# A change to a kernel

A Trainium2 kernel in Tile. Each change is traced through the code before it is run; then its result is given, and at the end why.

## The inputs

From the reference program:

~~~python
D_MODEL = 1024
BATCH = 1
SEQ = 2048
DEPTH = 1
D_INNER = D_MODEL
HEAD_DIM = 64
N_HEADS = D_INNER // HEAD_DIM
N_MIXERS = 2
GRID_W = 64
NA_ROWS = 8
NA_COLS = 16
NA_QBLOCK = 16
NA_KBLOCK = NA_QBLOCK + NA_COLS
DIL_PAIRS = ((128, 1), (512, 4), (2048, 16))
N_DIL_GROUPS = len(DIL_PAIRS)
RMS_EPS = 1e-6
NEG_INF = -1e30
kernel_name = "hybrid_natten_dilated_encoder"
_drawn_inputs = setup_inputs
def setup_inputs(seed: int = 0) -> dict:
    key = jax.random.key(seed)
    ks = jax.random.split(key, 10)
    f32 = jnp.float32
    n_in_a = 4 * D_INNER
    n_in_b = (3 * N_DIL_GROUPS + 1) * D_INNER
    return {
        "x": jax.random.normal(ks[0], (BATCH, SEQ, D_MODEL), f32),
        "norm_0": 1.0 + 0.02 * jax.random.normal(ks[1], (D_MODEL,), f32),
        "w_in_0": jax.random.normal(ks[2], (D_MODEL, n_in_a), f32) * D_MODEL ** -0.5,
        "rpb_0": 0.02 * jax.random.normal(ks[3], (N_HEADS, 2 * NA_ROWS - 1, 2 * NA_COLS - 1), f32),
        "w_out_0": jax.random.normal(ks[4], (D_INNER, D_MODEL), f32) * D_INNER ** -0.5,
        "norm_1": 1.0 + 0.02 * jax.random.normal(ks[5], (D_MODEL,), f32),
        "w_in_1": jax.random.normal(ks[6], (D_MODEL, n_in_b), f32) * D_MODEL ** -0.5,
        "w_out_1": jax.random.normal(ks[7], (D_INNER, D_MODEL), f32) * D_INNER ** -0.5,
        "norm_f": 1.0 + 0.02 * jax.random.normal(ks[8], (D_MODEL,), f32),
    }
def setup_inputs(seed=0):
    import zlib
    import numpy as np
    out = dict(_drawn_inputs(seed))
    spreads = {}
    factors = {'norm_0': 8.0, 'rpb_0': 24.106, 'norm_f': 8.985}
    for name, (base, spread) in spreads.items():
        noise = np.random.default_rng([zlib.crc32(name.encode()), seed]).standard_normal(out[name].shape)
        drawn = base * np.exp(spread * noise) if base else spread * noise
        out[name] = __import__('jax').numpy.asarray(drawn.astype(out[name].dtype))
    for name, factor in factors.items():
        out[name] = (out[name] * factor).astype(out[name].dtype)
    return out
~~~

## The kernel

This version passes the check below. Parts that the changes do not touch are left out, as marked.

~~~python
from contextlib import ExitStack
from types import SimpleNamespace
import numpy as np
import concourse.bass as bass
import concourse.tile as tile
from concourse import mybir
from concourse._compat import with_exitstack
from concourse.masks import make_identity
F32 = mybir.dt.float32
F32R = mybir.dt.float32r
BF16 = mybir.dt.bfloat16
I32 = mybir.dt.int32
AF = mybir.ActivationFunctionType
OP = mybir.AluOpType
PSUM = bass.MemoryType.PSUM
DRAM = bass.MemoryType.DRAM
S, D, H, HD = 2048, 1024, 16, 64
ROWS, GW, KH, KW = 32, 64, 8, 16
NK = D // 128
NU = 4 * D // 256
NP = H // 2
EPS = 1e-6
ROOT = (0.703952253, 2.38924456)
ROOT_K = 2 * (2 * ROOT[0]) ** 2
# ... lines 25 to 31 stand in the diff
WIDE = 23
FIRST = [0, 0, 1, 2, 3, 4, 5, 6]
TABLE_AT = {"mid": 0, "top": 1012, "end": 1748}
KINDS = {"q": 0, "k": 4, "v": 8, "g": 12}
def bias_tables(rpb):
    out = []
    for q0, k0, n in TABLES.values():
        for quad in range(2):
            got = []
            for g in range(4 * quad, 4 * quad + 4):
                qr, col, c, kr = np.ogrid[q0:q0 + 4, :8, :WIDE, k0:k0 + n]
                qc, kc = g * 8 + col, 8 * FIRST[g] + c
                rs = np.clip(qr - KH // 2, 0, ROWS - KH)
                cs = np.clip(qc - KW // 2, 0, GW - KW)
                ok = (kr >= rs) & (kr < rs + KH) & (kc >= cs) & (kc < cs + KW)
                b = rpb[:, np.clip(kr - qr + KH - 1, 0, 2 * KH - 2), np.clip(kc - qc + KW - 1, 0, 2 * KW - 2)]
                got.append(np.where(ok, b, np.float32(NEG)).reshape(NP, 2, 32, -1))
            out.append(np.concatenate(got, axis=2).transpose(0, 2, 1, 3).reshape(NP, 128, -1))
    return np.concatenate(out, axis=2)
@with_exitstack
def build(ctx, tc, x, xr, xt, wg, bias, w_out, n0, nf, out):
    nc = tc.nc
    ctx.enter_context(tc.manual_schedule())
    dram = ctx.enter_context(tc.tile_pool(name="dram", bufs=1, space=DRAM))
    qd = [dram.tile([128, S], F32, name=f"qd{p}") for p in range(NP)]
# ... lines 57 to 63 stand in the diff
    wod = {f: dram.tile([128, 4, 2, 512], F32, name=f"wod{f}") for f in ("T1", "T2", "T3", "T4")}
    def pool(name, bufs):
        p = ctx.enter_context(tc.tile_pool(name=name, bufs=bufs))
        return lambda shape, dt, nm: p.tile(shape, dt, name=nm, tag=name)
    one = ctx.enter_context(tc.tile_pool(name="one", bufs=1))
    xs = pool("xs", 32)
    wp = pool("wp", 8)
    raw = pool("raw", 6)
    kp = pool("kp", 1)
    qp = pool("qp", 2)
    vp = pool("vp", 2)
    vhalf = []
    def vh(shape, dt, nm):
        if not vhalf:
            t = vp([128, 1024], dt, nm)
            vhalf.extend((t[:, :512], t[:, 512:]))
        return vhalf.pop(0)
    khalf = []
    def kh(shape, dt, nm):
        if not khalf:
            t = kp([128, 2048], dt, nm)
            khalf.extend((t[:, :512], t[:, 1024:1536]))
        return khalf.pop(0)
    sp = pool("sp", 2)
    xp = pool("xp", 8)
    mkp = pool("mkp", 1)
    pt = pool("pt", 1)
# ... lines 91 to 96 left out
    ev = pool("ev", 8)
# ... lines 98 to 100 left out
    def bank(n, name):
        return banks.tile([128, n], F32, name=name, tag="bank")
    z = ev([128, 512], BF16, "z")
    nc.vector.memset(z, 0.0)
    zp = bank(512, "zp")
    for _ in range(8):
        nc.tensor.matmul(zp, z[:, :128], z, start=True, stop=True)
    ident = one.tile([128, 128], F32, name="ident")
    make_identity(nc, ident)
# ... lines 110 to 130 left out
    def load_item(it):
        kind, a, b = it
        t = raws[it] = raw([128, 512], F32, "raw")
# ... lines 134 to 140 left out
    def use_item(it):
        kind, a, b = it
# ... lines 143 to 147 left out
        elif kind == "w":
            u, ph = a
            if KINDS["v"] <= u < KINDS["g"]:
                t = t.rearrange("p (k c) -> p k c", c=256)
                a = u // 2 * 2, ph
# ... lines 153 to 155 left out
                s = slice(u % 2 * 256, u % 2 * 256 + 256)
# ... lines 157 to 168 left out
    def square(t, half, tile_):
# ... lines 170 to 172 left out
        i = 2 * (t % 4) + half
# ... lines 174 to 183 left out
    def diagonal(c, home=ev, late=False):
        dg = home([128, 512], F32, "dg")
        for i in range(4):
            to, f = dg[:, i * 128:(i + 1) * 128], rt[:, 4 * c + i:4 * c + i + 1]
            if late:
                nc.scalar.activation(to, ident, AF.Copy, scale=f)
            else:
                nc.vector.tensor_scalar(to, ident, f, None, op0=OP.mult)
# ... lines 192 to 195 left out
        if home is not ev:
            return residue
        residue()
    def spread_rstd(c):
        p = bank(512, "prb")
# ... lines 201 to 215 left out
    units_two = [(k, j) for j in range(3) for k in "kqg"]
# ... lines 217 to 219 left out
    for n, (k, j, ph, c) in enumerate(halves):
        for u in units(k, j):
            last_use["w", (u, ph)] = n
# ... lines 223 to 225 left out
    for n, (k, j, ph, c) in enumerate(halves):
        a = (KINDS[k] + j, ph)
        wi = [("w", (u, ph), b) for b in range(4) for u in units(k, j)] if a not in seen else []
# ... lines 229 to 238 left out
    state = dict(used=0, loaded=0, half=-1, done_halves=0, event=0.0)
    def may_use(it):
        kind, a, b = it
        d = state["done_halves"]
        if kind == "w":
# ... lines 244 to 246 left out
            return sum(1 + (KINDS["v"] <= t[0] < KINDS["g"]) for t in live | {tiles_(a, b)}) <= 8
        if kind == "x":
            return sum(last_use["x", i] >= d for i in {i[2] for i in items[:state["used"]] if i[0] == "x"} - {b}) < 2
# ... lines 250 to 279 left out
    def store(key, lag, f):
        n = len(later)
        while n and later[n - 1][0] > clock[0] + lag:
            n -= 1
        later.insert(n, (clock[0] + lag, key, f))
# ... lines 285 to 290 left out
        assert all(k in written for k in keys), keys
# ... lines 292 to 296 left out
    def evac(kind, hp, c, p, then):
        tmp = ev([128, 512], F32, "tmp")
        nc.vector.tensor_tensor(lay(kind, tmp), of(kind, p), lay(kind, rb[c]), OP.mult)
        then.append(lambda: give(kind, hp, c, tmp))
    def give(kind, hp, c, t, bank_=False):
        while sum(e[1][0] in "kqg" for e in later) > 1:
            later.pop(0)[2]()
        s = slice(c * 512, c * 512 + 512)
        written.add((kind, hp, c))
        to, at = (lambda o: lay(kind, o), of(kind, t)) if bank_ else (lambda o: o, t)
        if kind == "g":
            sg = ev([128, 512], F32, "sg")
            nc.scalar.activation(to(sg), at, AF.Tanh, scale=0.5)
            nc.vector.scalar_tensor_tensor(to(sg), to(sg), 1.0, at, op0=OP.add, op1=OP.mult)
            store(("g", hp, c), 12, lambda: nc.sync.dma_start(sgd[hp][:, s], sg))
            return
        if bank_:
            t = ev([128, 512], F32, kind)
            nc.scalar.activation(to(t), at, AF.Copy, scale=HD ** -0.5 if kind == "q" else 1.0)
        elif kind == "q":
            nc.scalar.activation(t, t, AF.Copy, scale=HD ** -0.5)
        store((kind, hp, c), 12, lambda: nc.sync.dma_start((qd if kind == "q" else kd)[hp][:, s], t))
    def group(w, a, c, n):
        p = bank(512, "pp")
        for k in range(NK):
# ... lines 322 to 324 left out
            cols = slice(k % 4 * 128, k % 4 * 128 + 128)
# ... lines 326 to 336 left out
    def evac_v(u, t, p):
        v = ev([128, 512], F32, "v")
# ... lines 339 to 341 left out
        store(("v", u, t), 8, lambda: nc.sync.dma_start(dst, v.rearrange("p (h d) -> p h d", h=4)))
# ... lines 343 to 346 left out
    def seven_products(us, c0, X1, also):
        seq = [(n, P) for n in range(len(us)) for P in order7]
        last = len(us) - 1
        A, F, B, U = {}, {}, {}, {}
        made, held = [0], []
        def load_w(n, f, home=raw):
            A[n, f] = home([128, 512], F32, "raw")
            k, j = us[n]
            b = 512 * quarter[f]
            nc.sync.dma_start(A[n, f], wg[KINDS[k] + j, :, b:b + 512])
        def form(n, P):
            src = A[n, uses[P][0]]
# ... lines 359 to 361 left out
        def sum_(n, f):
            a, b, o = {"S1": ("A21", "A22", OP.add), "S2": ("S1", "A11", OP.subtract),
                       "S3": ("A11", "A21", OP.subtract), "S4": ("A12", "S2", OP.subtract)}[f]
            A[n, f] = xp([128, 512], F32, "s") if f in ("S1", "S2") else A[n, {"S3": "A21", "S4": "A12"}[f]]
            nc.vector.tensor_tensor(A[n, f], A[n, a], A[n, b], o)
        def product(n, P):
            if P in (1, 6, 5):
                B[n, P] = bank(512, "pp")
# ... lines 370 to 372 left out
            for k in range(4):
                c = slice(k * 128, k * 128 + 128)
# ... lines 375 to 387 left out
        def out_(n, a, c, P, u, then):
            kind, j = us[n]
            tmp = ev([128, 512], F32, "tmp")
# ... lines 391 to 394 left out
            if c0 == 0 and c == 1 and held is not None:
                held.append(lambda: (scale(), give(kind, 2 * j + a, c, tmp)))
                return
            scale()
            then.append(lambda: give(kind, 2 * j + a, c, tmp))
# ... lines 400 to 417 left out
        def after(n, P, then):
# ... lines 419 to 423 left out
            elif P == 2:
                if c0 == 0:
                    evac(kind, 2 * j, c0, B[n, 2], then)
                else:
                    then.append(lambda kind=kind, j=j, p=B[n, 2]: give(kind, 2 * j, c0, p, True))
# ... lines 429 to 448 left out
        parts = SimpleNamespace(load=load_w, form=form, sum=sum_, product=product, keep=keep, after=after, scale_held=scale_held, B=B)
# ... lines 450 to 453 left out
    def load_x(c0, f, k, to, cols=slice(0, 512)):
# ... lines 455 to 466 left out
    def load_v0(u, a, b, t=None, cols=slice(0, 512), by=nc.sync):
        key = u, a, b
        if key not in VR:
            VR[key] = t or raw([128, 512], F32, "raw")
        o = 512 * b
        by.dma_start(VR[key][:, cols], wg[KINDS["v"] + 2 * u + a, :, o + cols.start:o + cols.stop])
    def split_v(u, a, b, ks=(0, 1), by=None, fresh=True):
# ... lines 474 to 476 left out
        s, k = slice(a * 256, a * 256 + 256), slice(ks[0], ks[-1] + 1)
# ... lines 478 to 494 left out
    def load_s(q, *js):
        for j in js:
            if q in vsp:
# ... lines 498 to 502 left out
                continue
            VR[q, j] = t = raw([128, 512], F32, "raw")
# ... lines 505 to 512 left out
    def part_of_values(p, X, P, i):
        o = slice(i * 128, i * 128 + 128)
        for k in range(4):
            x, w = X[uses[P][1]][k], [a[:, k % 2] for a in W[w_of[P][k // 2]]]
# ... lines 517 to 520 left out
    def stage_one():
# ... lines 522 to 524 left out
        spot = mkp([128, 3, 512], F32, "spot")
# ... lines 526 to 530 left out
        slots = {"T1": [(xs, 512)] * 8, "T2": [(mp, 512)] * 8, "T3": [(sp, 512)] * 2 + sixth,
                 "T4": [(mp, 512)] * 2 + [(qp, 512)] * 2 + [(vh, 512)] * 4}
# ... lines 533 to 535 left out
        def split(f, t, ks, scale=None):
            for k in ks:
                if f[0] == "T":
                    X1.setdefault(f, []).append(tuple(place_of(a) for a in slots[f][2 * k:2 * k + 2]))
# ... lines 540 to 551 left out
        def value_rows(j):
            spot = mkp([128, 3, 512], F32, "vs")
# ... lines 554 to 559 left out
        def value_sum(j, f):
# ... lines 561 to 564 left out
            if f in vsd:
                store(("vs", f, j), 3, lambda: nc.sync.dma_start(vsd[f][j], s))
        def value_split(j, f):
            h, l = ev([128, 512], F32R, "vsh"), ev([128, 512], F32R, "vsl")
            split_to(h, l, VS[f], None)
            for i, s in enumerate((h, l)):
                store(("vs", f, j, i), 5, lambda i=i, s=s: nc.sync.dma_start(vsp[f][j, i], s.bitcast(F32)))
# ... lines 572 to 590 left out
        def on(i, f, *a):
            todo.setdefault(i, []).append((f, a))
# ... lines 593 to 605 left out
        def first_values(k, ts=(0, 1, 2, 3)):
            x = X1["B%d1" % (k // 4 + 1)][k % 4]
            h, l = W[0, k // 2][0][:, k % 2], W[0, k // 2][1][:, k % 2]
            for m, (a, b) in enumerate(((x[0], h), (x[0], l), (x[1], h))):
                for t in ts:
                    if k == 0 and m == 0:
                        ps[t] = bank(512, "pv")
# ... lines 613 to 629 left out
        parts_ = slice(0, 256), slice(256, 512)
# ... lines 631 to 647 left out
        for k in range(4):
            if k == 0:
# ... lines 650 to 656 left out
                continue
# ... lines 658 to 677 left out
        for t in range(4):
            u = ev([128, 512], F32, "u1v")
# ... lines 680 to 692 left out
        load_rows(1, range(4), ev)
# ... lines 694 to 722 left out
        for n in range(2):
            for f in ("S1", "S2"):
                seven.sum(n, f)
# ... lines 726 to 728 left out
        for n in range(2):
            seven.sum(n, "S3")
# ... lines 731 to 745 left out
        load_rows(1, range(4, 8), ev)
# ... lines 747 to 751 left out
        on(14, seven.sum, 0, "S4")
        on(14, first_out, 2)
        on(14, stats, 1)
        on(16, seven.sum, 1, "S4")
        on(16, first_out, 3)
        on(16, diagonal, 1, ev, True)
        on(18, spread_rstd, 1)
        on(23, seven.scale_held)
        def ask_pair(a):
            spot = mkp([128, 3, 512], F32, "raw")
            for i, f in enumerate(("A21", "A22", "A11")):
                seven.load(a, f, lambda *_: spot[:, i])
        for a in (2, 4):
# ... lines 765 to 771 left out
            for i, n, f in ((4, a, "S1"), (4, a, "S2"), (5, b, "S1"), (5, b, "S2"), (6, a, "S3"), (7, b, "S3"), (8, a, "S4"), (9, b, "S4")):
                on(d[i], seven.sum, n, f)
        for n in range(E, len(us)):
# ... lines 775 to 779 left out
            for i, f in zip(d[2:], ("S1", "S2", "S3", "S4")):
                on(b + i, seven.sum, n, f)
# ... lines 782 to 801 left out
        def load_next(f):
            if f == "x11":
                spot2 = mkp([128, 3, 512], F32, "spot")
# ... lines 805 to 812 left out
        def split2(f, x, *ks):
            for k in ks:
                X2.setdefault(f, []).append((xs([128, 512], F32R, "h"), xs([128, 512], F32R, "l")))
# ... lines 816 to 818 left out
        on(N - 6, diagonal, 2, ev, True)
# ... lines 820 to 824 left out
        on(N - 1, diagonal, 3, ev, True)
# ... lines 826 to 829 left out
        def give_v(u, t, p, add):
            v = ev([128, 512], F32, "v")
# ... lines 832 to 835 left out
            store(("v", u, t), 8, lambda: nc.sync.dma_start(dst, v.rearrange("p (h d) -> p h d", h=4)))
        def late_value(P, i):
            if P in (6, 5):
                VB[P, i] = bank(512, "pv")
# ... lines 840 to 843 left out
            if P in (6, 7):
                U = U2 if P == 6 else U3
                U[i] = (ev if P == 6 else xp)([128, 512], F32, "u%d" % P)
# ... lines 847 to 879 left out
    def stage_two():
# ... lines 881 to 885 left out
        slots = {"T2": [(mp, 512)] * 8,
                 "T3": [(sp, 512)] * 2 + sixth[:5] + [(qp, 512)],
                 "T4": [(vh, 512)] * 4 + [(mp, 512)] * 2 + [sixth[5], (lp, 512)]}
        OW = {}
        def out_rows(k):
            def g():
                if k % 2:
                    spot = mkp([128, 3, 512], F32, "ow")
# ... lines 894 to 908 left out
        def out_split(k, f):
            def g():
                o = OW[{"T1": "B11", "T3": "B12", "T2": "B22", "T4": "B21"}[f]]
                h, l = ev([128, 512], F32R, "oh"), ev([128, 512], F32R, "ol")
                split_to(h, l, o, None)
                for i, s in enumerate((h, l)):
                    store(("ow", f, k, i), 5, lambda i=i, s=s: nc.sync.dma_start(wod[f][:, k, i], s.bitcast(F32)))
# ... lines 916 to 924 left out
        def also(n, i):
            if (n, i) in sums_at:
                sums_at[n, i]()
            if n == 0:
                if i == 0:
                    load_ahead()
                elif i == 1:
                    for f in load_bias(*order[0]):
# ... lines 933 to 937 left out
                if i == 3:
                    load_k(*order[0])()
                    load_q(*order[0])()
        ahead, run, _ = seven_products(units_two, 2, X2, also)
        U1, U2, U3, B = {}, {}, {}, {}
        def half(to, ps, u):
            nc.vector.scalar_tensor_tensor(to, ps, 0.5, u, op0=OP.mult, op1=OP.add)
        def give_v(u, t, ps, add):
            v = ev([128, 512], F32, "v")
            half(v, ps, add)
            dst = vd[u].rearrange("h n d -> n h d")[t * 128:t * 128 + 128]
            written.add(("v", u, t))
            store(("v", u, t), 8, lambda: nc.sync.dma_start(dst, v.rearrange("p (h d) -> p h d", h=4)))
        def values_product(P, i):
            if P == 1 and i == 2:
                khalf.clear()
            if P in (1, 6, 5):
                B[P, i] = bank(512, "pv")
# ... lines 956 to 964 left out
            elif P == 6:
                U2[i] = ev([128, 512], F32, "u2")
                half(U2[i], ps, U1[i])
            elif P == 7:
                U3[i] = xp([128, 512], F32, "u3")
                half(U3[i], ps, U1[i])
# ... lines 971 to 994 left out
        def form(f, x, *ks):
            for k in ks:
# ... lines 997 to 1000 left out
                X2.setdefault(f, []).append((h, l))
# ... lines 1002 to 1024 left out
            (4, 0): [(split_s, "S4", 0, 1)],
            (4, 1): [(split_s, "S4", 2, 3), (ahead, -9, -1), (ahead, -8, -1)],
            (4, 2): [(ahead, -7, -1)],
            (4, 3): [(ahead, -6, -1)],
            (3, 0): [(ahead, -5)],
            (3, 1): [(ahead, -4)],
            (3, 2): [(ahead, -3)],
            (3, 3): [(ahead, -2), (ahead, -1)],
        }
        for P in (1, 2, 6, 7, 5, 4, 3):
            for i in range(4):
                values_product(P, i)
                for f, *a in plan[P, i]:
                    f(*a)
        X2["B12"] = X2["T1"]
        for k in range(4):
            hh[k, 2], hl[k, 2] = X2["B11"][k]
            hh[k, 3], hl[k, 3] = X2["B12"][k]
            hh[4 + k, 2], hl[4 + k, 2] = X2["B21"][k]
            hh[4 + k, 3], hl[4 + k, 3] = X2["B22"][k]
        run()
    def projections():
        for n, (kind, j, ph, c) in enumerate(halves):
            state["half"] = n
            w = (KINDS[kind] + j, ph)
            for a in range(2):
                if n == len(halves) - 5 and a == 0:
                    for k in range(RES_EARLY):
# ... lines 1053 to 1059 stand in the diff
                p = yield from group(w, a, c, n)
                state["event"] = clock[0]
                give(kind, 2 * j + a, c, p, True)
# ... lines 1063 to 1069 stand in the diff
    def load_k(p, T):
        r0, r1, more = PARTS[T]
        base = 12 * (T > 1)
        a, b = r0 * GW, r1 * GW + more
        must(*[("k", p, c) for c in range(a // 512, (b + 511) // 512)])
# ... lines 1075 to 1081 stand in the diff
            nc.sync.dma_start(t[:, a - base * GW:b - base * GW], kd[p][:, a:b])
        return keys
    def load_q(p, T):
        must(("q", p, T))
        def queries():
            QT[p, T] = qp([128, 512], F32, "q")
            nc.sync.dma_start(QT[p, T], qd[p][:, T * 512:T * 512 + 512])
        return queries
    def load_v(p, T):
        r0, r1 = FRAME[T], FRAME[T] + TALL
        must(*[("v", p // 4, t) for t in range(r0 // 2, (r1 + 1) // 2)])
        rows = vd[p // 4][p % 4].rearrange("(r c s) d -> c r s d", c=8, s=8)[:, r0:r1]
        VT[p, T] = t = vp([128, 1024], F32, "vt").rearrange("p (s d) -> p s d", s=8)
        nc.sync.dma_start(t[:8 * TALL], rows)
    def load_sg(p, T):
        must(("g", p, T))
        SG[p, T] = sp([128, 512], F32, "sgt")
# ... lines 1099 to 1112 stand in the diff
    X, PT, ST = {}, {}, {}
    def by_column(t, rows):
        return t[:, :WIDE * TALL].rearrange("p (c r) -> p c r", r=TALL)[:, :, rows[0]:rows[0] + rows[1]]
    held = [None, None]
    def make_x():
        for half in range(2):
            for quad in range(2):
                for s in range(2):
                    X[quad, half, s] = t = xp([128, 512], F32, f"x{s}")[:, :24 * TALL]
                    nc.gpsimd.memset(t, 0.0)
            held[half] = HALF_ROWS[order[0][1]][half]
    def clear_x(T):
        stale = []
        for half in range(2):
            (u0, n0), (u1, n1) = held[half], HALF_ROWS[T][half]
            held[half] = u1, n1
            stale += [(half, a, b - a) for a, b in ((u0, min(u0 + n0, u1)), (max(u0, u1 + n1), u0 + n0)) if a < b]
        for quad in range(2):
            for half, a, n in stale:
                for s in range(2):
                    nc.gpsimd.memset(by_column(X[quad, half, s], (a, n)), 0.0)
    def scores(i, between=None):
        p, T, quad = pairs[i]
        kt, qt = KT[p, T // 2], QT[p, T]
        both = [bank(512, f"s{s}") for s in range(2)]
        places = {}
        for half, (u, n) in enumerate(HALF_ROWS[T]):
            for s in range(2):
                places[half, s] = both[s][:, 256 * half:256 * half + WIDE * n]
            for h in range(4):
                g = 4 * quad + h
                for s in range(2):
                    a = slice(s * 64, s * 64 + 64)
                    o = (FRAME[T] + u - 12 * (T > 1)) * GW + 8 * FIRST[g]
                    nc.tensor.matmul(places[half, s][h * 32:h * 32 + 32], qt[a, g * 64 + half * 32:g * 64 + half * 32 + 32],
                                     kt[a, o:o + n * GW].rearrange("p (r c) -> p r c", c=GW)[:, :, :WIDE],
                                     start=True, stop=True, skip_group_check=True)
# ... lines 1150 to 1156 stand in the diff
                                               table[s].rearrange("p (c r) -> p c r", c=WIDE), -1.0, 1e38,
                                               OP.add, OP.min, st[:, o:o + 1])
            if between and half == 0:
                between()
            for s in range(2):
                o = 2 * half + s
                nc.scalar.activation(xs_[s], xs_[s], AF.Exp, bias=st[:, o:o + 1], scale=-1.0,
                                     accum_out=st[:, 4 + o:5 + o])
    def normalise(i, both=False, between=None):
        st = ST.pop(i)
        nc.vector.reciprocal(st[:, 8:12], st[:, 4:8])
        _, T, quad = pairs[i]
        for half in range(2):
            for s in range(2):
                o = 8 + 2 * half + s
                t = by_column(X[quad, half, s], HALF_ROWS[T][half])
                if both and half:
                    nc.vector.tensor_scalar(t, t, st[:, o:o + 1], None, op0=OP.mult)
                elif both and s:
                    nc.scalar.activation(t, t, AF.Copy, scale=st[:, o:o + 1])
                else:
                    nc.gpsimd.tensor_scalar(t, t, st[:, o:o + 1], 1.0, op0=OP.mult, op1=OP.mult)
        if between:
            between()
    def turns(m):
        p, T = order[m]
# ... lines 1183 to 1200 stand in the diff
                    nc.scalar.activation(o, i_, AF.Copy)
        if m + 1 < cycles:
            clear_x(order[m + 1][1])
    def values(m):
        p, T = order[m]
        k = 8 * TALL
        o = bank(512, "o")
        vt = VT[p, T]
        t = PT.pop(m)
        for strip in range(8):
            for g0, g1 in [(0, 2), (2, 3)] if strip == 1 else [(max(strip - 1, 0), min(strip + 2, 8))]:
                for s in range(2):
                    b = max(g0, 1) - strip + 1
                    at = t[:k, (3 * s + b) * 512 + g0 * 32:(3 * s + b) * 512 + g0 * 32 + 32]
                    moving = bass.AP(tensor=at.tensor, offset=at.offset,
                                     ap=[at.ap[0], [32 if g0 == 0 else 544, g1 - g0], [256, 2], [1, 32]])
                    nc.tensor.matmul(o[s * 64:s * 64 + 64, g0 * 64:g1 * 64], vt[:k, strip, s * 64:s * 64 + 64],
                                     moving, start=strip == 0, stop=strip == 7, skip_group_check=True)
        del VT[p, T]
# ... lines 1220 to 1226 stand in the diff
    late = {}
    def late_loads():
        for j in range(2):
            nc.sync.dma_start(accs[j], bass.AP(tensor=nf.tensor, offset=nf.offset + 512 * j,
                                               ap=[[0, 128], [1, 512]]))
            store(("nf", j), 36, lambda j=j: nc.scalar.activation(accs[j], accs[j], AF.Copy, scale=float(D) ** 0.5 * NF_SCALE))
        late["nf"] = accs
    RES, G, Y = {}, {}, {}
    tiles = S // 128
    def og_ready(n):
        T = n // 4
        return all(("og", p, T) in written and clock[0] - stored_at[p, T] >= 12 for p in range(NP))
    def load_og(n):
# ... lines 1240 to 1246 stand in the diff
    def split_og(n):
        t = G[n]
        state["event"] = clock[0]
        h, l = wp([128, NK, 128], F32R, "gh"), wp([128, NK, 128], F32R, "gl")
        for j in range(2):
            s = slice(4 * j, 4 * j + 4)
            nc.scalar.activation(h[:, s], t[:, s], AF.Copy)
            nc.vector.tensor_tensor(l[:, s], t[:, s], h[:, s].bitcast(F32), OP.subtract)
        G[n] = [(h[:, i], l[:, i]) for i in range(NK)]
    squared = [0]
    def add_rows(n, j, ps):
        xr = RES.pop((n, j))
        state["event"] = clock[0]
        if n not in Y:
            Y[n] = [None, None], tiny.tile([128, 8], F32, name="st3")
        y, st = (raw if j and n < 1 else ev)([128, 512], F32, "y"), Y[n][1]
        Y[n][0][j] = y
        if n == tiles - 1:
            cut = [slice(0, 256), slice(256, 512)] if j else [slice(0, 512)]
            for s in cut:
                nc.vector.tensor_tensor(y[:, s], ps[:, s], xr[:, s], OP.add)
            for k, s in enumerate(cut):
                to = st[:, (j if k == 0 else 5):(j if k == 0 else 5) + 1]
                nc.scalar.activation(xr[:, s], y[:, s], AF.Square, scale=0.5 ** 0.5, accum_out=to)
            if j == 0:
                nc.vector.tensor_scalar(st[:, 6:7], st[:, 0:1], 0.5 * D * EPS, None, op0=OP.add)
                nc.scalar.activation(st[:, 7:8], st[:, 6:7], AF.Sqrt)
            else:
                nc.vector.tensor_scalar(st[:, 7:8], st[:, 1:2], st[:, 6:7], None, op0=OP.add)
            w = ev([128, 512], F32, "yw")
            nc.vector.scalar_tensor_tensor(w, y, 0.5 ** 0.5 / NF_SCALE, late["nf"][j], op0=OP.mult, op1=OP.mult)
            Y[n][0][j] = w
            squared[0] += 1
            return
        nc.vector.tensor_tensor(y, ps, xr, OP.add)
        def square():
            nc.scalar.activation(xr, y, AF.Square, scale=0.5 ** 0.5, accum_out=st[:, j:j + 1])
            squared[0] += 1
            if n == tiles - 2:
                w = Y[n][0][j] = ev([128, 512], F32, "yw")
                nc.vector.scalar_tensor_tensor(w, y, 0.5 ** 0.5 / NF_SCALE, late["nf"][j], op0=OP.mult, op1=OP.mult)
        store(("y", n, j), 5, square)
    def finish(n):
        y, st = Y[n]
        h, r, a = st[:, 2:3], st[:, 3:4], st[:, 4:5]
        def root():
            if n == tiles - 1:
                nc.scalar.activation(h, st[:, 5:6], AF.Sqrt, bias=st[:, 7:8], scale=1.0)
                nc.vector.reciprocal(r, h)
                return
            if n >= PLAIN:
                nc.vector.tensor_scalar(h, st[:, 0:1], st[:, 1:2], 0.5 * D * EPS, op0=OP.add, op1=OP.add)
# ... lines 1299 to 1303 left out
            nc.vector.tensor_scalar(h, st[:, 0:1], st[:, 1:2], 0.5 * D * EPS, op0=OP.add, op1=OP.add)
# ... lines 1305 to 1311 left out
        def scale():
            if n >= tiles - 2:
                nc.scalar.activation(y[0], y[0], AF.Copy, scale=r)
                nc.vector.tensor_scalar(y[1], y[1], r, None, op0=OP.mult)
            else:
                for j in range(2):
                    nc.vector.scalar_tensor_tensor(y[j], y[j], r, late["nf"][j], op0=OP.mult, op1=OP.mult)
        def send():
            for j in range(2):
                (nc.scalar if n == tiles - 1 and j == 0 else nc.sync).dma_start(
                    out[n * 128:n * 128 + 128, 512 * j:512 * j + 512], y[j])
        if ended[0]:
            store(("y", n), 12 if n >= tiles - 2 else 13, root)
            store(("y", n), 12 if n == tiles - 2 else 25, scale)
            store(("y", n), 44, send)
        else:
            roots.append((clock[0] + 8, n, root, scale, send))
    roots, rooted = [], []
    ended = [False]
    def run_roots(most=99):
        while roots and most and (roots[0][0] <= clock[0] or ended[0]):
            most -= 1
            _, n, root, scale, send = roots.pop(0)
            root()
            rooted.append((n, scale, send))
    def run_scales():
        while rooted:
# ... lines 1339 to 1345 stand in the diff
    ready = dict(loaded=2, split=1, res=RES_EARLY)
    def rows_due():
        n = ready["split"]
        return (n < ready["loaded"] and "turn" in ready and place[n] <= ready["turn"] + 3 and now() - late["loaded_at"][n] >= 40 \
                and sum(1 if hasattr(g, "rearrange") else 2 for g in G.values()) <= 6)
    def split_rows():
        n = ready["split"]
        if rows_due():
            split_og(n)
            ready["split"] += 1
            return True
    def outputs():
        loaded_at = late["loaded_at"] = {0: -1e9, 1: -1e9}
        def more_rows():
            load_res(*turns_[ready["res"]])
            ready["res"] += 1
        def ahead(k, i=0):
            n = ready["loaded"]
            if n < PLAIN and place[n] <= k + 4 and og_ready(n):
                load_og(n)
                loaded_at[n] = now()
                ready["loaded"] += 1
            if ready["res"] < min(squared[0] + RES_BUFS, k + 3, len(turns_)):
                more_rows()
            n = ready["split"]
            ready["turn"] = k
            if ended[0] and n < ready["loaded"] and place[n] <= k + 2 and now() - loaded_at[n] >= 28:
                split_og(n)
                ready["split"] += 1
        for k, (n, j) in enumerate(turns_):
# ... lines 1376 to 1382 left out
            p = bank(512, "po")
# ... lines 1384 to 1402 left out
    PAIRS = [(n, n + 1) for n in range(PLAIN, tiles - 2, 2)] + [(tiles - 1, tiles - 2)]
    LEADERS = 3
    A, F, B, U, V = {}, {}, {}, {}, {}
    TF = {}
    plain_of = {"B11": (0, 0), "B21": (1, 0), "B22": (1, 1)}
    def land(where, homes):
        for (f, k, i), h in zip(where, homes):
            TF.setdefault(f, [[None, None] for _ in range(4)])[k][i] = h
            nc.sync.dma_start(h.bitcast(F32), wod[f][:, k, i])
    parts7 = [(f, k, i) for f in ("T3", "T1", "T4") for k in range(4) for i in range(2)]
    def land_first():
        spot = mkp([128, 3, 512], F32R, "t")
        land(parts7[:9], [spot[:, i] for i in range(3)] +
             [mp([128, 512], F32R, "t") for _ in range(4)] + [p([128, 512], F32R, "t") for p in (sp, lp)])
    def land_rest():
        khalf.clear()
        land(parts7[9:17], [kh([128, 512], F32R, "t") for _ in range(2)] + [mp([128, 512], F32R, "t") for _ in range(6)])
        for f in ("A21", "A22"):
            load_rows_of(0, f, vh)
    def land_T2():
        for f in ("A21", "A22"):
            load_rows_of(1, f, vh)
        for m in range(LEADERS):
            load_rest_of(m)
        land([("T2", k, i) for k in range(4) for i in range(2)], [a[k, 1] for k in range(4) for a in (woh, wol)])
        for f in ("A21", "A22"):
            load_rows_of(2, f, qp)
    def land_T4():
        land(parts7[17:], sixths() + [sp([128, 512], F32R, "t")])
    def load_rows_of(m, f, home=None):
        n, half = PAIRS[m][int(f[1]) - 1], int(f[2]) - 1
# ... lines 1434 to 1440 stand in the diff
        nc.scalar.activation(t[:, 0], src, AF.Copy)
        nc.vector.tensor_tensor(t[:, 1], src, t[:, 0].bitcast(F32), OP.subtract)
    def sum_rows(m, f):
        a, b, o = {"S1": ("A21", "A22", OP.add), "S2": ("S1", "A11", OP.subtract),
                   "S3": ("A11", "A21", OP.subtract), "S4": ("A12", "S2", OP.subtract)}[f]
        A[m, f] = xp([128, 512], F32, "s") if f in ("S1", "S2") else A[m, {"S3": "A21", "S4": "S2"}[f]]
        nc.vector.tensor_tensor(A[m, f], A[m, a], A[m, b], o)
    def load_rest_of(m):
        n = PAIRS[m][0]
        RES[n, 0] = rbp([128, 512], F32, "xr")
        nc.sync.dma_start(RES[n, 0], x[n * 128:n * 128 + 128, :512])
    def add_rest(n, j, to):
        nc.gpsimd.dma_start(to, x[n * 128:n * 128 + 128, 512 * j:512 * j + 512], accum_op=OP.add)
    def second_p1(m, src):
        V[m] = rbp([128, 512], F32, "xp1")
        nc.scalar.activation(V[m], src, AF.Copy)
        add_rest(PAIRS[m][1], 1, V[m])
    def rows_product(m, P):
        n0, n1 = PAIRS[m]
        if P in (1, 6, 5):
            B[m, P] = bank(512, "py")
            for Q in {1: (2,), 6: (7, 4), 5: (3,)}[P]:
                B[m, Q] = B[m, P]
        t = F.pop((m, P))
        f = uses[P][1]
        for k in range(4):
            c = slice(k * 128, k * 128 + 128)
# ... lines 1468 to 1495 left out
    def rows_by_seven():
# ... lines 1497 to 1505 left out
        def on(i, f, *a):
            todo.setdefault(i, []).append((f, a))
        for i, f in ((0, "S1"), (0, "S2"), (1, "S3"), (3, "S4")):
            on(i, sum_rows, 0, f)
        for i, f in ((2, "S1"), (2, "S2"), (3, "S3"), (4, "S4")):
            on(i, sum_rows, 1, f)
        for i, f in ((8, "S1"), (9, "S2"), (10, "S3"), (12, "S4")):
            on(i, sum_rows, 2, f)
        for m in range(E, len(PAIRS)):
            s = seq.index((m, 6)) - 1
            for d, f in ((-12, "A11"), (-10, "A21"), (-9, "A22"), (-7, "A12")) if m == E else \
                    ((-10, "A11"), (-10, "A21"), (-10, "A22"), (-8, "A12")):
                on(s + d, load_rows_of, m, f)
            for d, f in ((-6, "S1"), (-5, "S2"), (-3, "S3"), (-1, "S4")):
                on(s + d, sum_rows, m, f)
            on(s - 2, load_rest_of, m)
        for i, m in ((4, 0), (5, 1), (7, 2)):
            on(i, lambda m=m: second_p1(m, U[m, 1]))
        for i, s in enumerate(seq):
            if i >= 2 * E:
                on(i - LEAD, form_rows, *s)
        land_T4()
        for m in range(E):
            form_rows(m, 2)
        for i, (m, P) in enumerate(seq):
            rows_product(m, P)
            for d in sorted(todo):
                if d <= i:
# ... lines 1534 to 1547 stand in the diff
    alive = [True]
    def feed(n, calm=0):
        credit[0] += n
        while credit[0] > 0 or credit[0] > -calm_debt and clock[0] - state["event"] < calm:
            if alive[0]:
                got = next(fill, None)
                if got is None:
                    alive[0] = False
                    continue
            else:
                got = next(outs, None)
                if got is None:
                    due(max(credit[0], 0.0))
                    credit[0] = min(credit[0], 0.0)
                    return
            credit[0] -= got
            due(got)
    def later_loads(fs, lag, step):
        for k, f in enumerate(fs):
            store(("load",), lag + k * step, f)
    def all_loads():
        while any(e[1][0] == "load" for e in later):
            later.pop(0)[2]()
    def begin(m):
        all_loads()
        quiet[0] = False
        if m >= 1:
            later_loads([lambda: load_sg(*order[m - 1])], 1, 0)
        if m == cycles - 1:
            later_loads([land_first], 1.5, 0)
            later_loads([lambda f=f, i=i: load_rows_of(i, f) for i in ((2, 0, 1) if PLAIN <= 6 else (0, 1)) for f in ("A11", "A12")], 10, 0.5)
        if m == cycles:
            later_loads([land_rest], 4, 0)
        if m < cycles:
            later_loads([lambda: load_v(*order[m])], 4, 0)
        if m + 1 < cycles:
# ... lines 1584 to 1589 stand in the diff
    make_x()
    for m in range(cycles + 1):
        a = amount[m] - 8
        begin(m)
        feed(HEAD)
        if m:
            due_here = []
            quiet[0] = True
            if a < 12 and m > 8 and m % 2:
                normalise(2 * m - 1, True, lambda: due_here.append(split_rows() or consume(1, turn=True)))
            else:
                normalise(2 * m - 1, True)
            most, behind = 99 if a > 12 else 0 if rows_due() else 1, bool(rooted)
            run_scales()
            if not (behind or any(due_here)):
                run_roots(most)
            for k in range(3):
                if m == 1 and k == 2:
                    pass
                elif a > 12 or not any(due_here) and (k < 1 or k < 2 and m > 8 and m % 2 == 0):
                    got = split_rows()
                    due_here.append(got)
                    if not got:
                        consume(1, turn=True)
                    elif a < 12 and m % 2 == 0 and len(items) - state["used"] == 8:
                        feed(a * 0.2)
                        consume(1, turn=True)
                feed(a * 0.2 + (8 - HEAD if k == 0 else 0))
# ... lines 1618 to 1623 left out
        if m == cycles:
# ... lines 1625 to 1631 left out
        else:
            scores(2 * m)
            if m == 0:
                feed(first)
# ... lines 1636 to 1644 left out
    store(("roots",), 8, lambda: (run_roots(), run_scales()))
# ... lines 1646 to 1649 left out
def kernel(**inputs):
# ... lines 1651 to 1669 left out
    args = [nc.dram_tensor(f"in_{n}_dram", a.shape, mybir.dt.from_np(a.dtype), kind="ExternalInput").ap()
            for n, a in arrays.items()]
    args.append(nc.dram_tensor("out_0_dram", (S, D), F32, kind="ExternalOutput").ap())
# ... lines 1673 to 1677 left out
~~~

## The check

Each version is built for the chip and then run in the instruction-level simulator with its race detector on. The run must end, and the outputs must be finite and agree with the reference within bounds. A version can fail by a data race, a semaphore race, a deadlock, NaN or inf, wrong values, a read of memory that it has not written, or a refusal by the build. The simulator fills memory that was never written with NaN and refuses most reads of bytes that still belong to an earlier tile. Tile gives a tile its slot at its first write; tiles of one tag take their slots in the order in which the code first writes them, while other ready work may be reordered; a deadlock over slots is found when the kernel is built.

## Change 1, to the kernel above

~~~diff
--- before.py
+++ after.py
@@ -25,7 +25,8 @@
 NF_SCALE = -2 * ROOT[0] * 0.375 * ROOT_K ** 2
 NEG = -1e30
 RES_BUFS, RES_EARLY = 3, 1
-PLAIN = 4
+PLAIN = 2
+SHARED = 3
 FRAME, TALL = [0, 4, 12, 17], 15
 HALF_ROWS = [[(0, 8), (0, 11)], [(0, 11), (4, 11)], [(0, 11), (4, 11)], [(3, 11), (7, 8)]]
 TABLES = {"mid": (8, 4, 11), "top": (0, 0, 8), "end": (28, 24, 8)}
@@ -57,7 +58,7 @@
     kd = [dram.tile([128, S], F32, name=f"kd{p}") for p in range(NP)]
     sgd = [dram.tile([128, S], F32, name=f"sgd{p}") for p in range(NP)]
     vd = [dram.tile([4, S, 128], F32, name=f"vd{u}") for u in range(2)]
-    ogd = [dram.tile([128, 4, NP, 128], F32, name=f"ogd{T}") for T in range(4)]
+    ogd = [dram.tile([128, NP, 4, 128], F32, name=f"ogd{T}") for T in range(4)]
     vsd = {f: dram.tile([4, 128, 512], F32, name=f"vsd{f}") for f in ("S1", "S4")}
     vsp = {f: dram.tile([4, 2, 128, 512], F32, name=f"vsp{f}") for f in ("S2", "S3")}
     vu1 = dram.tile([4, 128, 512], F32, name="vu1")
@@ -1053,7 +1054,7 @@
                         load_res(*turns_[k])
                 if n == len(halves) - 1:
                     if a == 0:
-                        store(("ogl",), 20, lambda: (load_og(0), load_og(1)))
+                        store(("ogl",), 24, lambda: (load_og(0), load_og(1)))
                     else:
                         store(("og0",), 19, lambda: split_og(0))
                 consume(1)
@@ -1063,7 +1064,8 @@
             state["done_halves"] = n + 1
     KT, VT, QT, EM, SG = {}, {}, {}, {}, {}
     stored_at = {}
-    order = [(p, T) for p in range(NP) for T in (1, 0)] + [(p, T) for p in range(NP - 2) for T in (2, 3)]
+    order = [(p, T) for p in range(SHARED) for T in (1, 0, 2, 3)]
+    order += [(p, T) for p in range(SHARED, NP) for T in (1, 0)] + [(p, T) for p in range(SHARED, NP - 2) for T in (2, 3)]
     order += [(NP - 2, 2), (NP - 1, 2), (NP - 1, 3), (NP - 2, 3)]
     pairs = [(p, T, quad) for p, T in order for quad in range(2)]
     PARTS = {1: (4, 19, 8), 0: (0, 4, 0), 2: (12, 28, 0), 3: (28, 32, 0)}
@@ -1075,7 +1077,7 @@
         def keys():
             if T in (1, 2):
                 khalf.clear()
-                KT[p, T // 2] = (kp([128, 2048], F32, "kt") if p % 2 == 0 else mkp([128, 1536], F32, "kt"))[:, :1344]
+                KT[p, T // 2] = (mkp([128, 1536], F32, "kt") if len(KT) % 2 else kp([128, 2048], F32, "kt"))[:, :1344]
             t = KT[p, T // 2]
             if T == 2:
                 nc.gpsimd.memset(t[:, 1280:1288], 0.0)
@@ -1099,14 +1101,16 @@
         nc.sync.dma_start(SG[p, T], sgd[p][:, T * 512:T * 512 + 512])
     kinds_of = {0: ("top", "mid"), 1: ("mid", "mid"), 2: ("mid", "mid"), 3: ("mid", "end")}
     BRINGS = {0: "top", 1: "mid", 2: "mid", 3: "end"}
-    def load_bias(p, T):
+    def table_at(p, T, kind):
+        return p, 0 if p < SHARED else T // 2, kind
+    def load_bias(p, T, upto=2):
         fs = []
         kind = BRINGS[T]
         w = 2 * WIDE * TABLES[kind][2]
-        EM[p, T // 2, kind] = []
-        for quad in range(2):
+        got = EM.setdefault(table_at(p, T, kind), [])
+        for quad in range(len(got), upto):
             t = mp([128, 512], F32, "em")[:, :w]
-            EM[p, T // 2, kind].append([t[:, :w // 2], t[:, w // 2:]])
+            got.append([t[:, :w // 2], t[:, w // 2:]])
             o = TABLE_AT[kind] + quad * w
             fs.append(lambda t=t, o=o, w=w: nc.sync.dma_start(t, bias[p, :, o:o + w]))
         return fs
@@ -1150,7 +1154,7 @@
         ST[i] = st = tiny.tile([128, 12], F32, name="st")
         for half, (u, n) in enumerate(HALF_ROWS[T]):
             xs_ = [by_column(X[quad, half, s], HALF_ROWS[T][half]) for s in range(2)]
-            table = EM[p, T // 2, kinds_of[T][half]][quad]
+            table = EM[table_at(p, T, kinds_of[T][half])][quad]
             for s in range(2):
                 o = 2 * half + s
                 nc.vector.tensor_tensor_reduce(xs_[s], places[half, s].rearrange("p (r c) -> p c r", c=WIDE),
@@ -1183,18 +1187,21 @@
         k = 8 * TALL
         PT[m] = pt([128, 3072], F32, "pta")
         t = PT[m].rearrange("p (s b n c) -> p b s n c", s=2, b=3, c=64)
-        for b in range(3):
-            ph = [bank(512, f"ph{h}") for h in range(2)]
+        ph = {}
+        for b, quad in ((0, 0), (1, 0), (0, 1), (2, 0), (1, 1), (2, 1)):
+            if quad == 0:
+                ph[b] = [bank(512, f"ph{h}") for h in range(2)]
             at = (2 - b) * k
-            for quad in range(2):
-                for half in range(2):
-                    for s in range(2):
-                        for h in range(2):
-                            q = slice(64 * h, 64 * h + 64)
-                            o = s * 256 + half * 128 + quad * 64
-                            nc.tensor.transpose(ph[h][:k, o:o + 64], X[quad, half, s][q, at:at + k], ident[q, q])
+            for half in range(2):
+                for s in range(2):
+                    for h in range(2):
+                        q = slice(64 * h, 64 * h + 64)
+                        o = s * 256 + half * 128 + quad * 64
+                        nc.tensor.transpose(ph[b][h][:k, o:o + 64], X[quad, half, s][q, at:at + k], ident[q, q])
+            if quad == 0:
+                continue
             for h in range(2):
-                o, i_ = t[:k, b, :, h::2], ph[h][:k].rearrange("p (s n c) -> p s n c", s=2, c=64)
+                o, i_ = t[:k, b, :, h::2], ph[b][h][:k].rearrange("p (s n c) -> p s n c", s=2, c=64)
                 if h:
                     nc.vector.tensor_copy(o, i_)
                 else:
@@ -1220,7 +1227,7 @@
         og = ev([128, 512], F32, "og")
         nc.vector.tensor_tensor(og, o, SG.pop((p, T)), OP.mult)
         def keep():
-            nc.sync.dma_start(ogd[T][:, :, p], og.rearrange("p (i q) -> p i q", i=4))
+            nc.sync.dma_start(ogd[T][:, p], og.rearrange("p (i q) -> p i q", i=4))
             written.add(("og", p, T))
             stored_at[p, T] = clock[0]
         store(("og", p, T), 4, keep)
@@ -1240,7 +1247,7 @@
         T, i = divmod(n, 4)
         must(*[("og", p, T) for p in range(NP)])
         G[n] = t = wp([128, NK, 128], F32, "ograw")
-        nc.sync.dma_start(t, ogd[T][:, i])
+        nc.sync.dma_start(t, ogd[T][:, :, i])
     def load_res(n, j):
         RES[n, j] = rbp([128, 512], F32, "xr")
         nc.sync.dma_start(RES[n, j], x[n * 128:n * 128 + 128, 512 * j:512 * j + 512])
@@ -1339,7 +1346,7 @@
             n, scale, send = rooted.pop(0)
             scale()
             store(("y", n), 18, send)
-    turns_ = [(0, 0), (1, 0), (2, 0), (0, 1), (1, 1), (2, 1), (3, 0), (3, 1)]
+    turns_ = [(0, 0), (1, 0), (0, 1), (1, 1)]
     place = {}
     for k, (n, j) in enumerate(turns_):
         place.setdefault(n, k)
@@ -1434,7 +1441,7 @@
         T, i = divmod(n, 4)
         must(*[("og", p, T) for p in range(NP) if p // 4 == half])
         A[m, f] = (home or raw)([128, 512], F32, "raw")
-        nc.sync.dma_start(A[m, f].rearrange("p (k q) -> p k q", k=4), ogd[T][:, i, 4 * half:4 * half + 4])
+        nc.sync.dma_start(A[m, f].rearrange("p (k q) -> p k q", k=4), ogd[T][:, 4 * half:4 * half + 4, i])
     def form_rows(m, P):
         src = A[m, uses[P][0]]
         F[m, P] = t = wp([128, 2, 512], F32R, "f")
@@ -1534,14 +1541,15 @@
                     for f, a in sorted(todo.pop(d), key=lambda e: e[0] is form_rows):
                         f(*a)
     cycles = len(order)
-    dense, end_of_it = 13.5, 24
-    amount = [dense] * 25
+    dense, end_of_it = 10.0, 24
+    many = 23
+    amount = [dense] * many
     first = 16
     amount[0] -= first / 2
     amount[1] += first
     calm_debt = 3
     HEAD = 5
-    amount += [(96 * (12 - len(units_two)) + 48 * PLAIN - sum(amount) - first - end_of_it) / (cycles - 25)] * (cycles - 25) + [end_of_it - 6]
+    amount += [(96 * (12 - len(units_two)) + 48 * PLAIN - sum(amount) - first - end_of_it) / (cycles - many)] * (cycles - many) + [end_of_it - 6]
     fill = projections()
     outs = outputs()
     credit = [0.0]
@@ -1584,6 +1592,8 @@
             nx = order[m + 1]
             later_loads([load_q(*nx), load_k(*nx)], 7, 5)
             later_loads(load_bias(*nx), 3, 1.5)
+            if order[m][0] < SHARED and order[m][1] == 2:
+                later_loads(load_bias(*order[m + 2], 1), 6, 0)
     stage_one()
     stage_two()
     attending[0] = True
~~~

### Trace

1. Hunks in order.
 - `PLAIN` 4→2, new `SHARED = 3`.
 - `ogd` becomes [128, NP, 4, 128] (DRAM). Its writer in `keep` and its readers in `load_og` and `load_rows_of` are re-indexed.
 - The `ogl` lag goes 20→24.
 - `order` runs all four T for p = 0..2 first.
 - `KT` picks `kp` or `mkp` by `len(KT) % 2`.
 - `load_bias`/`table_at`: the "mid" table is shared for p < 3 (tag `mp`), and `scores` looks it up by `table_at`.
 - `turns`: PE transposes are reordered, with banks held in `ph[b]`.
 - `turns_` shrinks to four turns.
 - `dense` 13.5→10, `many = 23`, and `amount` changes.
 - `begin` gets one early bias load.

2. `ogd`. The write `ogd[T][:, p]` is [128, 4, 128], matching `og` viewed as "p i q". `load_og` reads `[:, :, i]`, giving [128, 8, 128] in order of p. `load_rows_of` reads `[:, 4*half:4*half+4, i]`, giving [128, 4, 128]. The same elements go under the same names, and the last dim stays contiguous over 128 elements. This closes.

3. `order` has 12 + 10 + 6 + 4 = 32 entries, so `cycles` is 32. `amount` has 23 + 9 + 1 = 33 entries, one per `range(cycles + 1)`.

4. `KT` slots. The right side is evaluated before insertion, and no printed line deletes from `KT`.
 - (0,1) gets `kp` at len 0, (0,2) gets `mkp`, (1,1) `kp`, (1,2) `mkp`, (2,1) `kp`, (2,2) `mkp`.
 - (3,1) `kp`, (4,1) `mkp`, (5,1) `kp`, (6,1) `mkp`, (7,1) `kp`, (3,2) `mkp`, (4,2) `kp`, (5,2) `mkp`, (6,2) `kp`, (7,2) `mkp`.
 - Middle trip: (3,2) is loaded at m=21. The previous `mkp` owner, (6,1), was last scored at m=19.
 - End: (6,2) and (7,2) are both live over m=28..30, in different pools. At m=31 `land_first` takes `mkp`, whose owner (7,·) was last scored at m=30.
 This closes.

5. Bias tables. For p=0, T=1 fills (0,0,"mid") with two quads, T=0 adds "top", T=2 finds `len(got)` = 2 and adds none, and T=3 adds "end". At m=2 the extra call loads quad 0 of (1,1); at m=3 `range(1, 2)` loads quad 1. Both are in place before `scores` at m=4. Live `mp` tiles at m=3 are mid 2 + end 2 + next mid 2 = 6. The earlier order also held 6 at (0,0): mid, top, next mid. For p ≥ 3 the key is (p, T//2, kind), as before. Closed.

6. `turns`. The sequence (0,0),(1,0),(0,1),(2,0),(1,1),(2,1) gives each b its quad 0 before quad 1, and the copy follows quad 1. At most four `ph` banks are live: b=0 and 1, then b=1 and 2 after b=0 is copied. Could b=2 wait on b=0 for ever? The b=0 copies follow (0,1) and precede (2,0) in the code and need only earlier transposes. The bank pool's size is left out. No cycle shows in the printed lines.

7. Are the projections ready? One unit of credit is one matmul: `96 * (12 - 9)` = 288 for projections and `48 * PLAIN` = 96 for outputs, so a turn of 8 k × 3 products is 24.
 - Credit before cycle m is 10m + 24 for 2 ≤ m ≤ 23; the old value was 13.5m + 24.
 - (7,1) keys are now loaded at m=19 with 214 (old: m=13 with 199.5).
 - The gate for (7,0) is now loaded at m=22 with 244 (old: m=16 with 240).
 Each such deadline comes with at least the old credit. Closed.

8. `ogl`. The last half's a = 0 starts near 288 − 48 = 240, so `load_og` comes near 264, in m=23 (which begins at 254). The last T=0 entry is (7,0) at m=21. Its `values` run in cycle 22 and its store has lag 4, so about 258. `split_og(0)` comes near 264 + 19 = 283. The order holds.

9. `turns_`/`PLAIN`. `place` has keys 0 and 1. `ahead` tests `n < PLAIN` before `place[n]`, and `rows_due` tests `n < ready["loaded"]` first, so no missing key is read. `PAIRS` becomes (2,3),(4,5),…,(12,13),(15,14), seven pairs. The leaders' A11/A12 tiles are rows 2, 4 and 6, T = 0 and 1, written long before. Closed for names.

10. Which pool holds the output rows, and when? `y, st = (raw if j and n < 1 else ev)(...)`: the tile for turn (0,1) comes from `raw`, and `raw = pool("raw", 6)`. Other late users of `raw` are in `begin(31)`: `load_rows_of(i, f)` for i in (2, 0, 1) and f in ("A11", "A12"), six tiles with no `home`, at lags 10 to 12.5. Six plus one is seven for six slots. Do the lifetimes overlap?

11. Old timing. (0,1) was the fourth turn, ending near 288 + 96 = 384. Credit through m=24 was 361.5, so `y` came about m=26. With `roots` at +8, `run_roots` and `run_scales` once per cycle, and the send at +18, it left near 425, in m=29, while the six loads came at m=31. There was no overlap.

12. New timing. (0,1) is the third turn and ends near 288 + 72 = 360. `sum(amount)` over 23 entries is 238. The remaining nine get (384 − 238 − 16 − 24)/9 = 11.8 each. Credit before m=31 is 238 + 16 + 94.2 = 348.2, and after m=31 it is 360. The six loads fall due at 358.2 to 360.7, and any left are flushed by `all_loads()` at `begin(32)`. The send of `y` comes no earlier than about 360 + 8 + 18 = 386. So all seven tiles are wanted together, by a margin of some 26 units, far beyond `calm_debt = 3`.

13. Can an A tile be freed early? A11 is read by `sum_rows` S2 and S3, and A12 by S4. Those calls are printed inside `rows_by_seven`. The call of that function is left out, but its pair (15,14) needs `og` of (6,3), whose `values(31)` come in m=32, and its sums follow `outputs` on VectorE. So each A tile stays live past the write of `y`.

14. Both interleavings.
 - Six loads first: `nc.vector.tensor_tensor(y, ps, xr, OP.add)` waits for a `raw` slot. The readers that would free one are later VectorE instructions under `manual_schedule()`. The Trainium skill states that VectorE's queue is strict FIFO, so they sit behind the waiting add.
 - `y` before the last load: that load, on `nc.sync`, waits for `y` to be released. `y` is released by its own send, for n = 0 also on `nc.sync` and later in the code. The skill's DMA page says semaphore waits happen on the issuing sequencer before dispatch, so the send never issues.
 Either way the wait is circular.

15. Could `y` reuse a slot left by projection items? Those are gone by 288, but the six loads take every slot. Nothing printed enlarges `raw` or moves `y` to `ev`. The suspicion stands.

16. Weighing. Layout, tables, key slots, transposes and deadlines close on printed lines. The fault is the seventh live `raw` tile, reached on either tie order at the end of m=31. It is a slot cycle, expected to be found when the kernel is built. The remaining doubt is the hidden body of `outputs`, which could only shift the write by a few units. The forecast is a deadlock over the `raw` slots.

Verdict before the run: it deadlocks (chance of passing: 10 in 100).

### Result

The version deadlocked.

~~~text
DeadlockException: Deadlock detected!
Tile raw_10833 (needed by I-10834, InstDMACopy from kernel.py::1444) is waiting for a slot of tag 'raw' (without tag= or offset=, a tile's tag is its name) of pool 'raw' (bufs=6); all of that tag's slots are held by raw_10817, raw_10820, raw_10822, raw_10828, raw_10830, y_10824.
If the tiles on a line above must be live at the same time, raise bufs= for their tag or give some of them another tag.
  line 1683, in kernel: with tile.TileContext(nc) as tc:
~~~

## Trying a fix

Step 14's second order, with step 10's count: `y_10824` and the five loads raw_10817, 10820, 10822, 10828 and 10830 hold the six slots, and raw_10833, the last load (line 1444), waits. `add_rows` must take this `y` outside `raw`; `ev` already holds its other rows.

~~~diff
--- before.py
+++ after.py
@@ -1267,5 +1267,5 @@
         if n not in Y:
             Y[n] = [None, None], tiny.tile([128, 8], F32, name="st3")
-        y, st = (raw if j and n < 1 else ev)([128, 512], F32, "y"), Y[n][1]
+        y, st = ev([128, 512], F32, "y"), Y[n][1]
         Y[n][0][j] = y
         if n == tiles - 1:
~~~

Six loads then meet six `raw` slots. The risk moves to `ev`, with 8 slots: rows (0,0), (1,0), (0,1) and (1,1) make four, and one or two `og` tiles make at most six. The earlier eight turns likely reached four rows there too. Left-out `ev` writes early in `rows_by_seven` could still fill the pool before the first sends, and the deadlock may have hidden a later fault. Chance of passing: 69 in 100.

The patched version passed the check.

The run confirms that six loads fit six `raw` slots once `y` leaves, and that `ev` has room; the patched version was not run on a chip. The patch cures the fault and keeps the whole change, giving up one `ev` slot until `y` is sent. "`add_rows` must take this `y` outside `raw`" is too strong: loading one of the six tiles later could also serve. The comparison with the earlier eight turns remains a guess.

## Why change 1 failed

Tiles that live together under one tag may not exceed its `bufs`; the message gives the rule, and `pool("raw", 6)` gives the count. Before the change, time protected these lines: `y` came near 384 and was sent near 425, while the six loads came after 442.5. The edge that closes the cycle, issue order on the sync queue, is read from the code and is likely, since the message names only holders.

On a chip. The build stops while the instructions are being ordered, so no program exists and nothing reaches a chip.

The trace in hindsight. Steps 10 to 14 decided it; the second ordering in step 14 is what the message shows.

Step 7 is false in "Each such deadline comes with at least the old credit". The keys for (6,2), whose j = 3 is not in `units_two`, are loaded at m=27 with 254 + 4·11.78 = 301.1, against 13.5·27 + 24 = 388.5 before; both lie past the 288 that the projections take. The patched version keeps that order and passes, so no failure came from it.

Step 6 left the bank pool unseen; the passing run settles that it suffices. Step 13's order of sums after `outputs`, and step 15, rest on left-out bodies; the holders listed agree with both.

To carry over. When a change shortens or reorders a timed schedule, recompute when each tile of a small shared tag is first written and released, and count those live together against `bufs`; an unchanged line choosing the pool can be what overflows.
